# A change to a kernel

A Trainium2 kernel in Tile. Each change is traced through the code before it is run; then its result is given, and at the end why.

## The inputs

From the reference program:

~~~python
D_MODEL = 1024
BATCH = 1
SEQ = 512
DEPTH = 1
CHUNK = 64
NORM_EPS = 1e-6
A_WIDTH = D_MODEL // 2
A_EXPAND = 128
A_HEADS = A_WIDTH // A_EXPAND
A_DV = A_WIDTH // A_HEADS
B_HEADS = 4
B_DK = 64
B_DV = 2 * B_DK
B_QK = B_HEADS * B_DK
B_V = B_HEADS * B_DV
ROPE_BASE = 10000.0
C_HEADS = 4
C_DK = 64
C_DV = 128
C_QK = C_HEADS * C_DK
C_V = C_HEADS * C_DV
GK_RANK = 16
GK_NORMALIZER = 16.0
N_BRANCHES = 3
SPLIT_SIZES = (A_WIDTH, A_WIDTH, A_WIDTH, A_WIDTH,
               B_QK, B_QK, B_V, B_V,
               C_QK, C_QK, C_V, C_V, GK_RANK,
               N_BRANCHES * D_MODEL)
PROJ_WIDTH = int(sum(SPLIT_SIZES))
SPLIT_POINTS = tuple(int(s) for s in np.cumsum(SPLIT_SIZES)[:-1])
FFN_HIDDEN = ((8 * D_MODEL + 3 * 256 - 1) // (3 * 256)) * 256
kernel_name = "hybrid_hgrn2_retnet_gla_gated_trunk"
_drawn_inputs = setup_inputs
def setup_inputs(seed: int = 0) -> dict:
    key = jax.random.key(seed)
    ks = jax.random.split(key, 17)
    f32 = jnp.float32
    nrm = jax.random.normal
    return {
        "x": nrm(ks[0], (BATCH, SEQ, D_MODEL), f32),
        "norm_mix": 1.0 + 0.02 * nrm(ks[1], (DEPTH, D_MODEL), f32),
        "w_in": nrm(ks[2], (DEPTH, D_MODEL, PROJ_WIDTH), f32) * D_MODEL ** -0.5,
        "lb_logits": 0.1 * nrm(ks[3], (DEPTH, A_WIDTH), f32),
        "w_gk_up": nrm(ks[4], (DEPTH, GK_RANK, C_QK), f32) * GK_RANK ** -0.5,
        "b_gk": 0.1 * nrm(ks[5], (DEPTH, C_QK), f32),
        "gn_a": 1.0 + 0.02 * nrm(ks[6], (DEPTH, A_DV), f32),
        "gn_c": 1.0 + 0.02 * nrm(ks[7], (DEPTH, C_DV), f32),
        "w_br_a": nrm(ks[8], (DEPTH, A_WIDTH, D_MODEL), f32) * A_WIDTH ** -0.5,
        "w_br_b": nrm(ks[9], (DEPTH, B_V, D_MODEL), f32) * B_V ** -0.5,
        "w_br_c": nrm(ks[10], (DEPTH, C_V, D_MODEL), f32) * C_V ** -0.5,
        "w_out": nrm(ks[11], (DEPTH, D_MODEL, D_MODEL), f32) * D_MODEL ** -0.5,
        "norm_ffn": 1.0 + 0.02 * nrm(ks[12], (DEPTH, D_MODEL), f32),
        "w_ffn_gate": nrm(ks[13], (DEPTH, D_MODEL, FFN_HIDDEN), f32) * D_MODEL ** -0.5,
        "w_ffn_up": nrm(ks[14], (DEPTH, D_MODEL, FFN_HIDDEN), f32) * D_MODEL ** -0.5,
        "w_ffn_down": nrm(ks[15], (DEPTH, FFN_HIDDEN, D_MODEL), f32) * FFN_HIDDEN ** -0.5,
        "norm_final": 1.0 + 0.02 * nrm(ks[16], (D_MODEL,), f32),
    }
def setup_inputs(seed=0):
    import zlib
    import numpy as np
    out = dict(_drawn_inputs(seed))
    spreads = {}
    factors = {'b_gk': 3.937, 'gn_a': 8.0, 'gn_c': 8.0, 'norm_ffn': 4.331, 'norm_final': 2.857}
    for name, (base, spread) in spreads.items():
        noise = np.random.default_rng([zlib.crc32(name.encode()), seed]).standard_normal(out[name].shape)
        drawn = base * np.exp(spread * noise) if base else spread * noise
        out[name] = __import__('jax').numpy.asarray(drawn.astype(out[name].dtype))
    for name, factor in factors.items():
        out[name] = (out[name] * factor).astype(out[name].dtype)
    return out
~~~

## The kernel

This version passes the check below. Lines that stand in the diff are not repeated here, as marked.

~~~python
import math
from contextlib import ExitStack
import concourse.bass as bass
import concourse.tile as tile
from concourse import mybir
from concourse._compat import with_exitstack
F32 = mybir.dt.float32
F32R = mybir.dt.float32r
U32 = mybir.dt.uint32
AF = mybir.ActivationFunctionType
ALU = mybir.AluOpType
P = 128
L = 512
D = 1024
KT = D // P
NT = L // P
FFN = 2816
FT = FFN // P
EPS = 1e-6
SIZES = (512, 512, 512, 512, 256, 256, 512, 512, 256, 256, 512, 512, 16, 3072)
NAMES = ("a_q", "a_f", "a_i", "a_g", "b_q", "b_k", "b_v", "b_g", "c_q", "c_k", "c_v", "c_g", "c_r", "gates")
OFF = {}
_o = 0
for _n, _s in zip(NAMES, SIZES):
    OFF[_n] = _o
# ... lines 26 to 32 stand in the diff
def trunk_kernel(ctx: ExitStack, tc: tile.TileContext, xT, vecs, w_main, w_v, w_r, w_gk, w_br, w_out, w_gu,
                 w_down, masks, diag, rot, out):
    nc = tc.nc
# ... lines 36 to 43 stand in the diff
    def temp(shape=(P, L), dtype=F32, name="t"):
        return tpool.tile(list(shape), dtype, tag="t", name=name)
    def psj(shape=(P, L)):
# ... lines 47 to 67 stand in the diff
        return (hi[:, :sz].rearrange("p (k n) -> p k n", n=n), lo[:, :sz].rearrange("p (k n) -> p k n", n=n))
    def mm3(ps, ah, al, bh, bl, start, stop):
# ... lines 70 to 78 stand in the diff
            lo = xpool.tile([P, L], F32R, tag=f"xl{kt}", name=f"xl{kt}")
            xw = temp(name="xw")
            nc.vector.tensor_scalar(xw, xs, col(wcol + kt), None, op0=ALU.mult)
# ... lines 82 to 136 stand in the diff
    lbe = cpool.tile([P, 4], F32, tag="lbe", name="lbe")
    lbr = cpool.tile([P, 4], F32, tag="lbr", name="lbr")
    lgt = vec[:, V_LB:V_LB + 4]
    nc.vector.tensor_tensor(lbe, lgt, lgt, op=ALU.subtract)
    nc.scalar.activation(lbe, lbe, AF.Exp)
    nc.vector.reciprocal(lbr, lbe)
    nc.vector.tensor_tensor(lbr, lbr, lbe, op=ALU.mult)
# ... lines 144 to 153 stand in the diff
            v = slot(name="v")
            nc.scalar.activation(v, pss[t], AF.Copy, scale=rcol[:, t:t + 1])
            vs.append(v)
        return vs
    vA = vevac(psA)
    def silu_q(ps, dst):
        z = temp(name="z")
        nc.vector.tensor_tensor(z, ps, R, op=ALU.mult)
        s = temp(name="sg")
        nc.scalar.activation(s, z, AF.Sigmoid)
        nc.gpsimd.tensor_tensor(dst, z, s, op=ALU.mult)
    unitsA = []
    for h in range(4):
        q, k, f = slot(name="qa"), slot(name="ka"), slot(name="fa")
        silu_q(proj(CH["a_q"] + h), q)
        ps = proj(CH["a_f"] + h)
        z = temp(name="z")
        nc.vector.tensor_tensor(z, ps, R, op=ALU.mult)
        s = temp(name="sp")
        nc.scalar.activation(s, z, AF.Sigmoid)
        nc.gpsimd.tensor_scalar(f, s, oml[:, h:h + 1], lbc[:, h:h + 1], op0=ALU.mult, op1=ALU.add)
        s2 = temp(name="sn")
# ... lines 176 to 218 stand in the diff
                            nc.tensor.matmul(ps[:, b, :], lhsT=k[sl, 2 * b * P:(2 * b + 1) * P],
                                             rhs=q[sl, (2 * b + 1) * P:(2 * b + 2) * P], start=True, stop=True)
                        nc.scalar.copy(pt2, ps)
                    else:
                        ps = psm((P, 2, 2 * P))
                        for b in range(2):
                            nc.tensor.matmul(ps[:, b, :], lhsT=k[sl, b * P:(b + 1) * P], rhs=q[sl, 2 * P:],
# ... lines 226 to 233 stand in the diff
                    qv = q.rearrange("p (b two h) -> p b two h", two=2, h=half)[:, :, 1, :]
                    kv = k.rearrange("p (b two h) -> p b two h", two=2, h=half)[:, :, 0, :]
                    nc.vector.tensor_tensor(qv, qv, cv[:, :, 0:1].to_broadcast([P, nb, half]), op=ALU.mult)
                    nc.vector.tensor_tensor(kv, kv, cv[:, :, 1:2].to_broadcast([P, nb, half]), op=ALU.mult)
                    if m < L // 2:
                        new = tt[:, off:off + nb]
                        nc.vector.tensor_tensor(new, cv[:, :, 0], cv[:, :, 1], op=ALU.mult)
# ... lines 241 to 247 stand in the diff
        ps = psm()
        for t in range(NT):
            nc.tensor.matmul(ps[:, t * P:(t + 1) * P], lhsT=vs[t][:, hs], rhs=ptd[:, t, :], start=t == 0, stop=False)
        for b in range(2):
            nc.tensor.matmul(ps[:, (2 * b + 1) * P:(2 * b + 2) * P], lhsT=vs[2 * b][:, hs], rhs=pt2[:, b, :],
                             start=False, stop=False)
# ... lines 254 to 295 stand in the diff
                else:
                    t = temp(name="mt")
# ... lines 298 to 406 stand in the diff
        xr = temp(name="xres")
        nc.scalar.dma_start(xr, xT[:, dt, :])
        ps = psj()
        for kt in range(KT):
            mm3(ps, wh[:, kt, :], wl[:, kt, :], mh[kt], ml[kt], kt == 0, kt == KT - 1)
        h = slot(name="hT")
# ... lines 413 to 420 stand in the diff
        for g in range(2):
            wh, wl = wload(w_gu[g, ft], KT, P)
            ps = psj()
            for kt in range(KT):
                mm3(ps, wh[:, kt, :], wl[:, kt, :], xh[kt], xl[kt], kt == 0, kt == KT - 1)
            pss.append(ps)
        z = temp(name="fz")
        nc.vector.tensor_tensor(z, pss[0], R2, op=ALU.mult)
        nc.scalar.activation(z, z, AF.Silu)
# ... lines 430 to 457 stand in the diff
    f32 = np.float32
    def cols(v):
        return v.reshape(-1, P).T
    def tiled(w):
        k, n = w.shape
        return w.reshape(k // P, P, n // P, P).transpose(2, 1, 0, 3)
    x = a["x"][0]
    w_in = a["w_in"][0]
    sec = {n: w_in[:, OFF[n]:OFF[n] + s] for n, s in zip(NAMES, SIZES)}
    def evenodd(w):
        w = w.reshape(D, 4, 32, 2)
        return np.concatenate([w[..., 0].reshape(D, P), w[..., 1].reshape(D, P)], axis=1)
    main = np.concatenate([tiled(w) for w in (sec["a_q"], sec["a_f"], sec["a_g"], evenodd(sec["b_q"]),
                                              evenodd(sec["b_k"]), sec["b_g"], sec["c_q"], sec["c_k"], sec["c_g"],
                                              sec["gates"])])
    w_v = np.stack([sec[n].reshape(4, 2, P, L).transpose(0, 2, 1, 3) for n in ("a_i", "b_v", "c_v")])
    w_r = sec["c_r"].reshape(KT, P, 16).transpose(1, 0, 2)
    w_br = np.stack([a[n][0].reshape(4, P, 4, 2, P).transpose(2, 1, 3, 0, 4) for n in ("w_br_a", "w_br_b", "w_br_c")])
# ... lines 476 to 484 stand in the diff
    lg = np.log(1.0 - 2.0 ** (-5.0 - np.arange(4, dtype=np.float64)))
    pos = np.arange(L, dtype=np.float64) - L // 2
    dq = np.exp(lg[:, None] * pos[None, :])[:, None, :]
    dk = np.exp(-lg[:, None] * pos[None, :])[:, None, :] * 64 ** -0.5
    rot = np.stack([(np.cos(ang) * dq).reshape(P, L), (np.sin(ang) * dq).reshape(P, L),
                    (np.cos(ang) * dk).reshape(P, L), (np.sin(ang) * dk).reshape(P, L)]).astype(f32)
    return {
        "xT": x.reshape(L, KT, P).transpose(2, 1, 0),
        "vecs": vecs,
        "w_main": main.reshape(NCHUNK, P, D),
        "w_v": w_v.reshape(3, 4, P, 1024),
        "w_r": w_r,
        "w_gk": a["w_gk_up"][0],
        "w_br": w_br.reshape(3, 4, P, 1024),
        "w_out": tiled(a["w_out"][0]).reshape(KT, P, D),
        "w_gu": np.stack([tiled(a["w_ffn_gate"][0]), tiled(a["w_ffn_up"][0])]).reshape(2, FT, P, D),
        "w_down": tiled(a["w_ffn_down"][0]),
        "masks": masks,
        "diag": diag,
        "rot": rot,
    }
def kernel(**inputs):
    import numpy as _np
    import concourse.bacc as _bacc
    import concourse.tile as _tile
    from concourse import mybir as _mybir
    from concourse.bass_utils import run_bass_kernel_spmd as _run
    nc = _bacc.Bacc("TRN2", target_bir_lowering=False, num_devices=1)
    arrays, args = {}, []
    for name, a in _layout(inputs).items():
        a = _np.ascontiguousarray(a)
        arrays[f"in_{name}_dram"] = a
        args.append(nc.dram_tensor(f"in_{name}_dram", a.shape, _mybir.dt.from_np(a.dtype), kind="ExternalInput").ap())
    args.append(nc.dram_tensor("out_0_dram", (KT, P, L), F32, kind="ExternalOutput").ap())
    with _tile.TileContext(nc) as tc:
        trunk_kernel(tc, *args)
    r = _run(nc, [arrays], core_ids=[0])
    got = r.results[0]["out_0_dram"]
    return _np.ascontiguousarray(got.reshape(D, L).T).reshape(1, L, D)
~~~

## The check

Each version is built for the chip and then run in the instruction-level simulator with its race detector on. The run must end, and the outputs must be finite and agree with the reference within bounds. A version can fail by a data race, a semaphore race, a deadlock, NaN or inf, wrong values, a read of memory that it has not written, or a refusal by the build. The simulator fills memory that was never written with NaN and refuses most reads of bytes that still belong to an earlier tile. Tile gives a tile its slot at its first write; tiles of one tag take their slots in the order in which the code first writes them, while other ready work may be reordered; a deadlock over slots is found when the kernel is built. The race detector takes semaphore waits and drains, with what follows from them, as order. Queue order serves between TensorE's matmuls and transposes, except in the row-tile case below; on another engine it does not order a compute instruction's write after an earlier compute instruction's read, whatever the distance. It also counts as data races, when nothing orders them, two engines on one PSUM bank and 32-partition quadrant, reads included; two matmuls from different row tiles of one tiling mode into one bank and quadrant; and two Pool instructions in which different Q7 cores both read or both write the same 16 partitions, the cores being counted from each operand's start partition. A wait on an engine's compute instruction covers its earlier compute instructions. Most reads of SBUF or PSUM bytes last written under another tensor's name are refused, padding included.

## Change 1, to the kernel above

~~~diff
--- before.py
+++ after.py
@@ -26,7 +26,7 @@
     _o += _s
 CH = {"a_q": 0, "a_f": 4, "a_g": 8, "b_q": 12, "b_k": 14, "b_g": 16, "c_q": 20, "c_k": 22, "c_g": 24, "gates": 28}
 NCHUNK = 52
-LEVELS = (2, 4, 8, 16, 32)
+LEVELS = (2, 4, 8, 16, 32, 64)
 V_NMIX, V_NFFN, V_NFIN, V_LB, V_BGK, V_GNA, V_GNC = 0, 8, 16, 24, 28, 30, 31
 NVEC = 32
 @with_exitstack
@@ -36,8 +36,10 @@
     cpool = ctx.enter_context(tc.tile_pool(name="cpool", bufs=1))
     xpool = ctx.enter_context(tc.tile_pool(name="xpool", bufs=1))
     wpool = ctx.enter_context(tc.tile_pool(name="wpool", bufs=3))
-    tpool = ctx.enter_context(tc.tile_pool(name="tpool", bufs=8))
-    spool = ctx.enter_context(tc.tile_pool(name="spool", bufs=56))
+    tpool = ctx.enter_context(tc.tile_pool(name="tpool", bufs=9))
+    spool = ctx.enter_context(tc.tile_pool(name="spool", bufs=44))
+    mix = ExitStack()
+    mpool = mix.enter_context(tc.tile_pool(name="mpool", bufs=2))
     psp = ctx.enter_context(tc.tile_pool(name="psp", bufs=4, space=bass.MemoryType.PSUM))
     def slot(shape=(P, L), dtype=F32, name="s"):
         return spool.tile(list(shape), dtype, tag="s", name=name)
@@ -47,21 +49,13 @@
         return psp.tile(list(shape), F32, tag="pj", name="pj", bufs=4)
     def psm(shape=(P, L)):
         return psp.tile(list(shape), F32, tag="pm", name="pm", bufs=4)
-    ones = cpool.tile([P, P], F32, tag="ones", name="ones")
-    nc.vector.memset(ones, 1.0)
-    epsc = cpool.tile([P, 1], F32, tag="epsc", name="epsc")
-    nc.vector.memset(epsc, EPS)
-    vec = cpool.tile([P, NVEC], F32, tag="vec", name="vec")
-    nc.scalar.dma_start(vec, vecs)
-    def col(i):
-        return vec[:, i:i + 1]
     def split(raw, hi, lo):
         nc.scalar.copy(hi, raw)
         nc.vector.tensor_tensor(lo, raw, hi.bitcast(F32), op=ALU.subtract)
     def wload(src, kt, n):
         raw = wpool.tile([P, 1024], F32, tag="wraw", name="wraw", bufs=3)
         hi = wpool.tile([P, 1024], F32R, tag="whi", name="whi", bufs=3)
-        lo = wpool.tile([P, 1024], F32R, tag="wlo", name="wlo", bufs=2)
+        lo = wpool.tile([P, 1024], F32R, tag="wlo", name="wlo", bufs=3)
         sz = kt * n
         nc.sync.dma_start(raw[:, :sz], src)
         split(raw[:, :sz], hi[:, :sz], lo[:, :sz])
@@ -70,9 +64,34 @@
         nc.tensor.matmul(ps, lhsT=ah, rhs=bh, start=start, stop=False)
         nc.tensor.matmul(ps, lhsT=ah, rhs=bl, start=False, stop=False)
         nc.tensor.matmul(ps, lhsT=al, rhs=bh, start=False, stop=stop)
-    def load_split(srcs, wcol, squares):
+    vec = cpool.tile([P, NVEC], F32, tag="vec", name="vec")
+    nc.scalar.dma_start(vec, vecs)
+    ones = cpool.tile([P, P], F32, tag="ones", name="ones")
+    nc.vector.memset(ones, 1.0)
+    mhalf = cpool.tile([P, NT], F32, tag="mhalf", name="mhalf")
+    nc.vector.memset(mhalf, -0.5)
+    def col(i):
+        return vec[:, i:i + 1]
+    def sumsq(ps, sq, first, last):
+        for t in range(NT):
+            nc.tensor.matmul(ps[:, t:t + 1], lhsT=sq[:, t * P:(t + 1) * P], rhs=ones[:, 0:1],
+                             start=first and t == 0, stop=last and t == NT - 1)
+    def rroot(ps, n, r):
+        nt = ps.shape[1]
+        m = tpool.tile([P, nt], F32, tag="rm", name="rm", bufs=2)
+        nc.vector.tensor_scalar(m, ps, 1.0 / n, EPS, op0=ALU.mult, op1=ALU.add)
+        nc.gpsimd.tensor_tensor(r, m, mhalf[:, :nt], op=ALU.pow)
+    def bcast(r):
+        nt = r.shape[1]
+        rb = temp((P, nt, P), name="rb")
+        nc.vector.tensor_copy(rb, r[:, :, None].to_broadcast([P, nt, P]))
+        ps = psm((P, nt * P))
+        for t in range(nt):
+            nc.tensor.matmul(ps[:, t * P:(t + 1) * P], lhsT=rb[:, t, :], rhs=dg[:, 0, :], start=True, stop=True)
+        return ps
+    def load_split(srcs, wcol):
         his, los = [], []
-        S = temp(name="ssum")
+        ps = psm((P, NT))
         for kt in range(KT):
             xs = srcs(kt)
             hi = xpool.tile([P, L], F32R, tag=f"xh{kt}", name=f"xh{kt}")
@@ -82,55 +101,48 @@
             split(xw, hi, lo)
             his.append(hi)
             los.append(lo)
-            if kt == 0:
-                nc.scalar.activation(S, xs, AF.Square)
-            else:
-                sq = temp(name="sq")
-                nc.scalar.activation(sq, xs, AF.Square)
-                nc.gpsimd.tensor_tensor(S, S, sq, op=ALU.add)
-        return his, los, S
-    def rnorm(S, tag):
-        ps = psm()
-        nc.tensor.matmul(ps, lhsT=ones, rhs=S, start=True, stop=True)
-        sd = temp(name="sd")
-        nc.scalar.activation(sd, ps, AF.Sqrt, bias=epsc, scale=1.0 / D)
-        R = xpool.tile([P, L], F32, tag=tag, name=tag)
-        nc.vector.reciprocal(R, sd)
-        return R
+            sq = temp(name="sq")
+            nc.scalar.activation(sq, xs, AF.Square)
+            sumsq(ps, sq, kt == 0, kt == KT - 1)
+        return his, los, ps
     def xsrc(kt):
         t = temp(name="xraw")
         eng = nc.scalar if kt % 2 else nc.sync
         eng.dma_start(t, xT[:, kt, :])
         return t
-    xh, xl, S1 = load_split(xsrc, V_NMIX, None)
+    w0 = wload(w_v[0, 0], 2, L)
+    xh, xl, ss1 = load_split(xsrc, V_NMIX)
+    dg = cpool.tile([P, 2, P], F32, tag="dg", name="dg")
+    nc.scalar.dma_start(dg, diag)
+    mk = mpool.tile([P, len(LEVELS), 2 * P], U32, tag="mk", name="mk", bufs=1)
+    nc.scalar.dma_start(mk, masks)
     def proj(ch):
         wh, wl = wload(w_main[ch], KT, P)
         ps = psj()
         for kt in range(KT):
             mm3(ps, wh[:, kt, :], wl[:, kt, :], xh[kt], xl[kt], kt == 0, kt == KT - 1)
         return ps
-    def vproj(i):
+    def vproj(i, pre=None):
         pss = [psj() for _ in range(NT)]
         for c in range(4):
-            wh, wl = wload(w_v[i, c], 2, L)
-            for t in range(NT):
-                for k in range(2):
-                    kt = 2 * c + k
-                    s = slice(t * P, (t + 1) * P)
-                    ps = pss[t]
-                    st, sp = kt == 0, kt == KT - 1
-                    nc.tensor.matmul(ps, lhsT=xh[kt][:, s], rhs=wh[:, k, :], start=st, stop=False)
-                    nc.tensor.matmul(ps, lhsT=xl[kt][:, s], rhs=wh[:, k, :], start=False, stop=False)
-                    nc.tensor.matmul(ps, lhsT=xh[kt][:, s], rhs=wl[:, k, :], start=False, stop=sp)
-        return pss
-    psA = vproj(0)
-    R = rnorm(S1, "R")
-    rc_ps = psm((P, NT))
-    for t in range(NT):
-        nc.tensor.matmul(rc_ps[:, t:t + 1], lhsT=S1[:, t * P:(t + 1) * P], rhs=ones[:, 0:1], start=True, stop=True)
+            wh, wl = pre if pre is not None and c == 0 else wload(w_v[i, c], 2, L)
+            order = [(t, k) for t in range(NT) for k in range(2)] if c else [(t, k) for k in range(2) for t in range(NT)]
+            for t, k in order:
+                kt = 2 * c + k
+                s = slice(t * P, (t + 1) * P)
+                ps = pss[t]
+                st, sp = kt == 0, kt == KT - 1
+                nc.tensor.matmul(ps, lhsT=xh[kt][:, s], rhs=wh[:, k, :], start=st, stop=False)
+                nc.tensor.matmul(ps, lhsT=xl[kt][:, s], rhs=wh[:, k, :], start=False, stop=False)
+                nc.tensor.matmul(ps, lhsT=xh[kt][:, s], rhs=wl[:, k, :], start=False, stop=sp)
+            if c < 3:
+                yield None
+        yield pss
+    (psA,) = [p for p in vproj(0, w0) if p is not None]
     rcol = cpool.tile([P, NT], F32, tag="rcol", name="rcol")
-    nc.scalar.activation(rcol, rc_ps, AF.Sqrt, bias=epsc, scale=1.0 / D)
-    nc.vector.reciprocal(rcol, rcol)
+    rroot(ss1, D, rcol)
+    R = xpool.tile([P, L], F32, tag="R", name="R")
+    nc.scalar.copy(R, bcast(rcol))
     lbc = cpool.tile([P, 4], F32, tag="lbc", name="lbc")
     oml = cpool.tile([P, 4], F32, tag="oml", name="oml")
     omk = cpool.tile([P, 4], F32, tag="omk", name="omk")
@@ -144,10 +156,6 @@
     nc.vector.tensor_tensor(lbc, lbr, lbr, op=ALU.subtract)
     nc.vector.tensor_scalar(oml, lbc, -1.0, 1.0, op0=ALU.mult, op1=ALU.add)
     nc.vector.tensor_scalar(omk, oml, 128 ** -0.5, None, op0=ALU.mult)
-    mk = cpool.tile([P, len(LEVELS) + 1, P], U32, tag="mk", name="mk")
-    nc.scalar.dma_start(mk, masks)
-    dg = cpool.tile([P, 2, P], F32, tag="dg", name="dg")
-    nc.scalar.dma_start(dg, diag)
     def vevac(pss):
         vs = []
         for t in range(NT):
@@ -176,43 +184,51 @@
         nc.scalar.activation(s2, z, AF.Sigmoid, scale=-1.0)
         nc.gpsimd.tensor_scalar(k, s2, omk[:, h:h + 1], None, op0=ALU.mult)
         unitsA.append((q, k, f, [(h, slice(0, P))]))
-    def gated(units):
-        res = {}
+    full = slice(0, P)
+    def gated(units, res):
         for q, k, f, heads in units:
             for h, _ in heads:
-                res[h] = (slot((P, NT, P), name="ptd"), slot((P, 2, P), name="pt2"), slot((P, 2, 2 * P), name="pt5"))
-        def tiles(q, k, sl, ps, rows, cols):
-            for t in range(NT):
-                nc.tensor.matmul(ps[rows, t, cols], lhsT=k[sl, t * P + rows.start:t * P + rows.stop],
-                                 rhs=q[sl, t * P + cols.start:t * P + cols.stop], start=True, stop=True)
-        full = slice(0, P)
+                res[h] = (mpool.tile([P, NT, P], F32, tag="pt0", name="ptd"),
+                          mpool.tile([P, 2, P], F32, tag="pt2", name="pt2"),
+                          mpool.tile([P, 2, 2 * P], F32, tag="pt1", name="pt5"))
+                ptd = res[h][0]
         for q, k, f, heads in units:
             for h, sl in heads:
                 ps = psm((P, NT, P))
-                tiles(q, k, sl, ps, full, full)
+                for t in range(NT):
+                    ts = slice(t * P, (t + 1) * P)
+                    nc.tensor.matmul(ps[:, t, :], lhsT=k[sl, ts], rhs=q[sl, ts], start=True, stop=True)
                 nc.vector.tensor_tensor(res[h][0], ps, dg[:, 0:1, :].to_broadcast([P, NT, P]), op=ALU.mult)
         tot = []
         for q, k, f, heads in units:
             nc.vector.tensor_tensor(q, q, f, op=ALU.mult)
-            tot.append((temp(name="tot"), f[:, :]))
+            tot.append((tpool.tile([P, L], F32, tag="tot", name="tot", bufs=2), f[:, :]))
+        yield
         m = 2
         off = 0
         while m <= L:
-            for u, (q, k, f, heads) in enumerate(units):
+            half = m // 2
+            nb = L // m
+            for q, k, f, heads in units:
                 for h, sl in heads:
                     ptd, pt2, pt5 = res[h]
-                    if m <= 32:
-                        ps = psm((P, NT, P))
-                        tiles(q, k, sl, ps, full, full)
-                        lv = LEVELS.index(m)
-                        nc.vector.copy_predicated(ptd, mk[:, lv:lv + 1, :].to_broadcast([P, NT, P]), ps)
-                    elif m <= P:
-                        for b in range(P // m):
-                            rows = slice(b * m, b * m + m // 2)
-                            cols = slice(b * m + m // 2, b * m + m)
-                            ps = psm((P, NT, P))
-                            tiles(q, k, sl, ps, rows, cols)
-                            nc.scalar.copy(ptd[rows, :, cols], ps[rows, :, cols])
+                    if m <= P:
+                        n = P // m
+                        rows = full if m < P else slice(0, half)
+                        ps = psm((P, 2 * P))
+                        for t in range(NT):
+                            rhs = q[sl, t * P:(t + 1) * P].rearrange("p (b two h) -> p b two h", two=2, h=half)[:, :, 1, :]
+                            nc.tensor.matmul(ps[rows, t * 64:(t + 1) * 64].rearrange("p (b h) -> p b h", h=half),
+                                             lhsT=k[sl, t * P + rows.start:t * P + rows.stop], rhs=rhs,
+                                             start=True, stop=True)
+                        dst = ptd.rearrange("p t i -> p (t i)")[rows].rearrange(
+                            "p (b two h) -> p b two h", two=2, h=half)[:, :, 1, :]
+                        src = ps[rows].rearrange("p (b h) -> p b h", h=half)
+                        if m < P:
+                            mask = mk[:, LEVELS.index(m), :].rearrange("p (b h) -> p b h", h=half)
+                            nc.vector.copy_predicated(dst, mask, src)
+                        else:
+                            nc.scalar.copy(dst, src)
                     elif m == 2 * P:
                         ps = psm((P, 2, P))
                         for b in range(2):
@@ -226,8 +242,6 @@
                                              start=True, stop=True)
                         nc.scalar.copy(pt5, ps)
             if m < L:
-                half = m // 2
-                nb = L // m
                 for u, (q, k, f, heads) in enumerate(units):
                     tt, cur = tot[u]
                     cv = cur.rearrange("p (b two) -> p b two", two=2)
@@ -241,7 +255,7 @@
                         tot[u] = (tt, new)
                 off += nb
             m *= 2
-        return res
+            yield
     def pv_gated(pts, vs, h):
         ptd, pt2, pt5 = pts
         hs = slice(h * P, (h + 1) * P)
@@ -254,42 +268,46 @@
         for b in range(2):
             nc.tensor.matmul(ps[:, 2 * P:], lhsT=vs[b][:, hs], rhs=pt5[:, b, :], start=False, stop=b == 1)
         return ps
-    def head_out(ps, gn, gch):
+    def head_out(ps, gn, g, o, h):
         sq = temp(name="osq")
         nc.scalar.activation(sq, ps, AF.Square)
-        ss = psm()
-        nc.tensor.matmul(ss, lhsT=ones, rhs=sq, start=True, stop=True)
-        sd = temp(name="osd")
-        nc.scalar.activation(sd, ss, AF.Sqrt, bias=epsc, scale=1.0 / P)
-        rr = temp(name="orr")
-        nc.vector.reciprocal(rr, sd)
-        o1 = temp(name="o1")
+        ss = psm((P, NT))
+        sumsq(ss, sq, True, True)
+        r = tpool.tile([P, NT], F32, tag="hr", name="hr", bufs=2)
+        rroot(ss, P, r)
+        yield
+        rb = bcast(r)
         if gn is None:
-            nc.vector.tensor_tensor(o1, ps, rr, op=ALU.mult)
+            nc.vector.tensor_tensor(g, g, rb, op=ALU.mult)
         else:
-            nc.vector.scalar_tensor_tensor(o1, ps, gn, rr, op0=ALU.mult, op1=ALU.mult)
-        pg = proj(gch)
-        gg = temp(name="gg")
-        silu_q(pg, gg)
-        nc.gpsimd.tensor_tensor(o1, o1, gg, op=ALU.mult)
+            nc.vector.scalar_tensor_tensor(g, g, gn, rb, op0=ALU.mult, op1=ALU.mult)
+        nc.vector.tensor_tensor(g, g, ps, op=ALU.mult)
         oh, ol = slot(dtype=F32R, name="oh"), slot(dtype=F32R, name="ol")
-        split(o1, oh, ol)
-        return oh, ol
+        split(g, oh, ol)
+        o[h] = (oh, ol)
+        yield
+    def mixer_gated(units, vs, gn, gs, o):
+        step = 2 if len(units) == 4 else 1
+        for u in range(0, len(units), step):
+            pts = {}
+            yield from gated(units[u:u + step], pts)
+            for h in sorted(pts):
+                yield from head_out(pv_gated(pts[h], vs, h), gn, gs[h], o, h)
     mrg = [None] * KT
+    mh, ml = [None] * KT, [None] * KT
     def branch(bi, os, last):
-        mh, ml = [], []
         for dt2 in range(KT // 2):
             wb = wload(w_br[bi, dt2], 8, P)
             for j in range(2):
                 dt = 2 * dt2 + j
                 pg = proj(CH["gates"] + bi * KT + dt)
-                pb = psj()
-                for kt in range(4):
-                    mm3(pb, wb[0][:, 4 * j + kt, :], wb[1][:, 4 * j + kt, :], os[kt][0], os[kt][1], kt == 0, kt == 3)
                 z = temp(name="gz")
                 nc.vector.tensor_tensor(z, pg, R, op=ALU.mult)
                 sg = temp(name="gs")
                 nc.scalar.activation(sg, z, AF.Sigmoid)
+                pb = psj()
+                for kt in range(4):
+                    mm3(pb, wb[0][:, 4 * j + kt, :], wb[1][:, 4 * j + kt, :], os[kt][0], os[kt][1], kt == 0, kt == 3)
                 if mrg[dt] is None:
                     mrg[dt] = slot(name="mrg")
                     nc.vector.tensor_tensor(mrg[dt], pb, sg, op=ALU.mult)
@@ -298,109 +316,139 @@
                     nc.vector.tensor_tensor(t, pb, sg, op=ALU.mult)
                     nc.gpsimd.tensor_tensor(mrg[dt], mrg[dt], t, op=ALU.add)
                 if last:
-                    a, b = slot(dtype=F32R, name="mh"), slot(dtype=F32R, name="ml")
-                    split(mrg[dt], a, b)
-                    mh.append(a)
-                    ml.append(b)
-        return mh, ml
-    def mixer_gated(units, vs, gn, gch):
-        os = [None] * 4
-        step = 2 if len(units) == 4 else 1
-        for u in range(0, len(units), step):
-            us = units[u:u + step]
-            pts = gated(us)
-            for h in sorted(pts):
-                os[h] = head_out(pv_gated(pts[h], vs, h), gn, gch + h)
-        return os
-    oA = mixer_gated(unitsA, vA, col(V_GNA), CH["a_g"])
-    wr_raw = cpool.tile([P, KT, 16], F32, tag="wrr", name="wrr")
-    wr_h = cpool.tile([P, KT, 16], F32R, tag="wrh", name="wrh")
-    wr_l = cpool.tile([P, KT, 16], F32R, tag="wrl", name="wrl")
-    nc.scalar.dma_start(wr_raw, w_r)
-    split(wr_raw, wr_h, wr_l)
-    psr = psj((16, L))
-    for kt in range(KT):
-        mm3(psr, wr_h[:, kt, :], wr_l[:, kt, :], xh[kt], xl[kt], kt == 0, kt == KT - 1)
-    cr = temp((16, L), name="cr")
-    nc.vector.tensor_tensor(cr, psr, R[:16, :], op=ALU.mult)
-    gkw = cpool.tile([16, 2 * P], F32, tag="gkw", name="gkw")
-    nc.scalar.dma_start(gkw, w_gk)
+                    mh[dt], ml[dt] = slot(dtype=F32R, name="mh"), slot(dtype=F32R, name="ml")
+                    split(mrg[dt], mh[dt], ml[dt])
+                yield
+    gA, gB, gC = {}, {}, {}
+    def gproj(name, g):
+        for h in range(4):
+            g[h] = slot(name="gg")
+            silu_q(proj(CH[name] + h), g[h])
+            yield
     unitsC = []
-    for j in range(2):
-        q, k, f = slot(name="qc"), slot(name="kc"), slot(name="fc")
-        ps = psm()
-        nc.tensor.matmul(ps, lhsT=gkw[:, j * P:(j + 1) * P], rhs=cr, start=True, stop=True)
-        z = temp(name="gkz")
-        nc.vector.tensor_scalar(z, ps, col(V_BGK + j), None, op0=ALU.add)
-        ab = temp(name="gka")
-        nc.scalar.activation(ab, z, AF.Abs)
-        nc.scalar.activation(ab, ab, AF.Exp, scale=-1.0)
-        nc.scalar.activation(ab, ab, AF.Ln, bias=ones[:, 0:1])
-        nc.vector.scalar_tensor_tensor(z, z, 0.0, ab, op0=ALU.min, op1=ALU.subtract)
-        nc.scalar.activation(f, z, AF.Exp, scale=1.0 / 16.0)
-        ps = proj(CH["c_q"] + j)
-        nc.vector.scalar_tensor_tensor(q, ps, 64 ** -0.5, R, op0=ALU.mult, op1=ALU.mult)
-        ps = proj(CH["c_k"] + j)
-        nc.vector.tensor_tensor(k, ps, R, op=ALU.mult)
-        unitsC.append((q, k, f, [(2 * j, slice(0, 64)), (2 * j + 1, slice(64, P))]))
-    vC = vevac(vproj(2))
-    oC = mixer_gated(unitsC, vC, col(V_GNC), CH["c_g"])
-    branch(0, oA, False)
-    rt = []
-    for j in range(4):
-        t = slot(name="rot")
-        nc.scalar.dma_start(t, rot[j])
-        rt.append(t)
+    vC = []
+    def c_in():
+        wr_raw = temp((P, KT, 16), name="wrr")
+        wr_h = temp((P, KT, 16), F32R, name="wrh")
+        wr_l = temp((P, KT, 16), F32R, name="wrl")
+        nc.scalar.dma_start(wr_raw, w_r)
+        gkw = temp((16, 2 * P), name="gkw")
+        nc.scalar.dma_start(gkw, w_gk)
+        split(wr_raw, wr_h, wr_l)
+        psr = psj((16, L))
+        for kt in range(KT):
+            mm3(psr, wr_h[:, kt, :], wr_l[:, kt, :], xh[kt], xl[kt], kt == 0, kt == KT - 1)
+        cr = temp((16, L), name="cr")
+        nc.vector.tensor_tensor(cr, psr, R[:16, :], op=ALU.mult)
+        yield
+        zs = []
+        for j in range(2):
+            q, k, f = slot(name="qc"), slot(name="kc"), slot(name="fc")
+            unitsC.append((q, k, f, [(2 * j, slice(0, 64)), (2 * j + 1, slice(64, P))]))
+            ps = psj()
+            nc.tensor.matmul(ps, lhsT=gkw[:, j * P:(j + 1) * P], rhs=cr, start=True, stop=True)
+            z = temp(name="gkz")
+            nc.vector.tensor_scalar(z, ps, col(V_BGK + j), None, op0=ALU.add)
+            ab = temp(name="gka")
+            nc.scalar.activation(ab, z, AF.Abs)
+            nc.scalar.activation(ab, ab, AF.Exp, scale=-1.0)
+            nc.scalar.activation(ab, ab, AF.Ln, bias=ones[:, 0:1])
+            nc.vector.scalar_tensor_tensor(z, z, 0.0, ab, op0=ALU.min, op1=ALU.subtract)
+            nc.scalar.activation(f, z, AF.Exp, scale=1.0 / 16.0)
+        for j in range(2):
+            q, k, f, _ = unitsC[j]
+            ps = proj(CH["c_q"] + j)
+            nc.vector.scalar_tensor_tensor(q, ps, 64 ** -0.5, R, op0=ALU.mult, op1=ALU.mult)
+            yield
+            ps = proj(CH["c_k"] + j)
+            nc.vector.tensor_tensor(k, ps, R, op=ALU.mult)
+            yield
+        for p in vproj(2):
+            if p is not None:
+                vC.extend(vevac(p))
+            yield
     qk = []
-    for n, name in ((0, "b_q"), (2, "b_k")):
-        z = []
-        for j in range(2):
-            ps = proj(CH[name] + j)
-            t = temp(name="rz")
-            nc.vector.tensor_tensor(t, ps, R, op=ALU.mult)
-            z.append(t)
-        dst = [slot(name="qb") for _ in range(2)]
-        for j in range(2):
-            a, b, c = temp(name="ra"), temp(name="rb"), temp(name="rc")
-            nc.gpsimd.tensor_tensor(a, z[0], rt[n + j], op=ALU.mult)
-            nc.vector.tensor_tensor(b, z[1], rt[n + 1 - j], op=ALU.mult)
-            nc.vector.tensor_tensor(c, a, b, op=ALU.add if j else ALU.subtract)
-            for h in range(4):
-                r = (h % 2) * 64 + j * 32
-                nc.gpsimd.dma_start(dst[h // 2][r:r + 32, :], c[h * 32:h * 32 + 32, :])
-        qk.append(dst)
-    qB, kB = qk
     vB = []
-    for t, ps in enumerate(vproj(1)):
-        s = tpool.tile([P, 4], F32, tag="vsum", name="vsum", bufs=2)
-        nc.vector.tensor_reduce(s, ps.rearrange("p (h v) -> p h v", h=4), axis=mybir.AxisListType.X, op=ALU.add)
-        nc.vector.tensor_scalar(s, s, rcol[:, t:t + 1], -1.0 / P, op0=ALU.mult, op1=ALU.mult)
-        v = slot(name="vb")
+    def b_in():
+        rt = []
+        for j in range(4):
+            t = mpool.tile([P, L], F32, tag=f"rot{j}", name="rot", bufs=1)
+            nc.scalar.dma_start(t, rot[j])
+            rt.append(t)
+        for n, name in ((0, "b_q"), (2, "b_k")):
+            z = []
+            for j in range(2):
+                ps = proj(CH[name] + j)
+                t = temp(name="rz")
+                nc.vector.tensor_tensor(t, ps, R, op=ALU.mult)
+                z.append(t)
+                yield
+            dst = [slot(name="qb") for _ in range(2)]
+            for j in range(2):
+                a, b, c = temp(name="ra"), temp(name="rb"), temp(name="rc")
+                nc.gpsimd.tensor_tensor(a, z[0], rt[n + j], op=ALU.mult)
+                nc.vector.tensor_tensor(b, z[1], rt[n + 1 - j], op=ALU.mult)
+                nc.vector.tensor_tensor(c, a, b, op=ALU.add if j else ALU.subtract)
+                for h in range(4):
+                    r = (h % 2) * 64 + j * 32
+                    nc.gpsimd.dma_start(dst[h // 2][r:r + 32, :], c[h * 32:h * 32 + 32, :])
+            qk.append(dst)
+        for p in vproj(1):
+            if p is not None:
+                for t, ps in enumerate(p):
+                    s = tpool.tile([P, 4], F32, tag="vsum", name="vsum", bufs=2)
+                    nc.vector.tensor_reduce(s, ps.rearrange("p (h v) -> p h v", h=4), axis=mybir.AxisListType.X,
+                                            op=ALU.add)
+                    nc.vector.tensor_scalar(s, s, rcol[:, t:t + 1], -1.0 / P, op0=ALU.mult, op1=ALU.mult)
+                    v = slot(name="vb")
+                    for h in range(4):
+                        hs = slice(h * P, (h + 1) * P)
+                        nc.scalar.activation(v[:, hs], ps[:, hs], AF.Identity, bias=s[:, h:h + 1],
+                                             scale=rcol[:, t:t + 1])
+                    vB.append(v)
+            yield
+    def mixer_b(o):
+        qB, kB = qk
         for h in range(4):
+            sl = slice((h % 2) * 64, (h % 2) * 64 + 64)
+            q, k = qB[h // 2], kB[h // 2]
             hs = slice(h * P, (h + 1) * P)
-            nc.scalar.activation(v[:, hs], ps[:, hs], AF.Identity, bias=s[:, h:h + 1], scale=rcol[:, t:t + 1])
-        vB.append(v)
-    oB = []
-    for h in range(4):
-        sl = slice((h % 2) * 64, (h % 2) * 64 + 64)
-        q, k = qB[h // 2], kB[h // 2]
-        hs = slice(h * P, (h + 1) * P)
-        pts = []
-        for t in range(NT):
-            n = L - t * P
-            ps = psm((P, n))
-            nc.tensor.matmul(ps, lhsT=k[sl, t * P:(t + 1) * P], rhs=q[sl, t * P:], start=True, stop=True)
-            pt = slot((P, n), name="ptb")
-            nc.vector.tensor_tensor(pt[:, :P], ps[:, :P], dg[:, 1, :], op=ALU.mult)
-            if n > P:
-                nc.scalar.copy(pt[:, P:], ps[:, P:])
-            pts.append(pt)
-        po = psm()
-        for t in range(NT):
-            nc.tensor.matmul(po[:, t * P:], lhsT=vB[t][:, hs], rhs=pts[t], start=t == 0, stop=t == NT - 1)
-        oB.append(head_out(po, None, CH["b_g"] + h))
-    branch(2, oC, False)
-    mh, ml = branch(1, oB, True)
+            pts = []
+            for t in range(NT):
+                n = L - t * P
+                ps = psm((P, n))
+                nc.tensor.matmul(ps, lhsT=k[sl, t * P:(t + 1) * P], rhs=q[sl, t * P:], start=True, stop=True)
+                pt = mpool.tile([P, n], F32, tag=f"pt{t}", name="ptb")
+                nc.vector.tensor_tensor(pt[:, :P], ps[:, :P], dg[:, 1, :], op=ALU.mult)
+                if n > P:
+                    nc.scalar.copy(pt[:, P:], ps[:, P:])
+                pts.append(pt)
+                if t == 1:
+                    yield
+            yield
+            po = psm()
+            for t in range(NT):
+                nc.tensor.matmul(po[:, t * P:], lhsT=vB[t][:, hs], rhs=pts[t], start=t == 0, stop=t == NT - 1)
+            yield from head_out(po, None, gB[h], o, h)
+    def weave(mains, side, rate):
+        acc = 0.0
+        done = False
+        for g in mains:
+            for _ in g:
+                acc += rate
+                while acc >= 1.0:
+                    acc -= 1.0
+                    if not done and next(side, StopIteration) is StopIteration:
+                        done = True
+        for _ in side:
+            pass
+    oA, oB, oC = [None] * 4, [None] * 4, [None] * 4
+    weave([gproj("a_g", gA), c_in(), b_in()], mixer_gated(unitsA, vA, col(V_GNA), gA, oA), 1.35)
+    weave([gproj("c_g", gC), gproj("b_g", gB), branch(0, oA, False)], mixer_gated(unitsC, vC, col(V_GNC), gC, oC), 1.75)
+    weave([branch(2, oC, False)], mixer_b(oB), 2.0)
+    for _ in branch(1, oB, True):
+        pass
+    mix.close()
     hT = []
     def hsrc(dt):
         wh, wl = wload(w_out[dt], KT, P)
@@ -413,8 +461,12 @@
         nc.vector.tensor_tensor(h, ps, xr, op=ALU.add)
         hT.append(h)
         return h
-    xh, xl, S2 = load_split(hsrc, V_NFFN, None)
-    R2 = rnorm(S2, "R")
+    xh, xl, ss2 = load_split(hsrc, V_NFFN)
+    rc2 = cpool.tile([P, NT], F32, tag="rc2", name="rc2")
+    rroot(ss2, D, rc2)
+    R2 = xpool.tile([P, L], F32, tag="R", name="R2")
+    nc.scalar.copy(R2, bcast(rc2))
+    hpool = ctx.enter_context(tc.tile_pool(name="hpool", bufs=12))
     hid = []
     for ft in range(FT):
         pss = []
@@ -430,28 +482,51 @@
         nc.gpsimd.tensor_tensor(z, z, R2, op=ALU.mult)
         hr = temp(name="hr")
         nc.vector.tensor_tensor(hr, pss[1], z, op=ALU.mult)
-        a, b = slot(dtype=F32R, name="hh"), slot(dtype=F32R, name="hl")
+        a = slot(dtype=F32R, name="hh")
+        b = hpool.tile([P, L], F32R, tag="h", name="hl") if ft < 12 else slot(dtype=F32R, name="hl")
         split(hr, a, b)
         hid.append((a, b))
-    S3 = temp(name="ssum")
+    HW = L // 2
+    ss3 = [psm((P, 2)) for _ in range(2)]
+    r3 = [cpool.tile([P, 2], F32, tag=f"r3{i}", name=f"r3{i}") for i in range(2)]
+    parts = ((0, 8), (8, 15), (15, 22))
+    def residual(ps, dt, half):
+        cs = slice(half * HW, half * HW + HW)
+        nc.vector.tensor_tensor(hT[dt][:, cs], ps, hT[dt][:, cs], op=ALU.add)
+        sq = temp((P, HW), name="sq")
+        nc.scalar.activation(sq, hT[dt][:, cs], AF.Square)
+        for t in range(2):
+            nc.tensor.matmul(ss3[half][:, t:t + 1], lhsT=sq[:, t * P:(t + 1) * P], rhs=ones[:, 0:1],
+                             start=dt == 0 and t == 0, stop=dt == KT - 1 and t == 1)
     for dt in range(KT):
-        ps = psj()
-        for lo, hi in ((0, 8), (8, 15), (15, 22)):
+        ws = []
+        last = dt == KT - 1
+        if not last:
+            ps = psj()
+        for lo, hi in parts:
             wh, wl = wload(w_down[dt, :, lo:hi, :], hi - lo, P)
-            for kt in range(lo, hi):
-                mm3(ps, wh[:, kt - lo, :], wl[:, kt - lo, :], hid[kt][0], hid[kt][1], kt == 0, kt == FT - 1)
-        nc.vector.tensor_tensor(hT[dt], ps, hT[dt], op=ALU.add)
-        if dt == 0:
-            nc.scalar.activation(S3, hT[dt], AF.Square)
-        else:
-            sq = temp(name="sq")
-            nc.scalar.activation(sq, hT[dt], AF.Square)
-            nc.gpsimd.tensor_tensor(S3, S3, sq, op=ALU.add)
-    R3 = rnorm(S3, "R")
-    for dt in range(KT):
-        y = temp(name="y")
-        nc.vector.scalar_tensor_tensor(y, hT[dt], col(V_NFIN + dt), R3, op0=ALU.mult, op1=ALU.mult)
-        (nc.scalar if dt % 2 else nc.sync).dma_start(out[dt], y)
+            ws.append((wh, wl))
+            if not last:
+                for kt in range(lo, hi):
+                    mm3(ps, wh[:, kt - lo, :], wl[:, kt - lo, :], hid[kt][0], hid[kt][1], kt == 0, kt == FT - 1)
+        if not last:
+            for half in range(2):
+                residual(ps[:, half * HW:half * HW + HW], dt, half)
+            continue
+        for half in range(2):
+            cs = slice(half * HW, half * HW + HW)
+            ps = psj((P, HW))
+            for (lo, hi), (wh, wl) in zip(parts, ws):
+                for kt in range(lo, hi):
+                    mm3(ps, wh[:, kt - lo, :], wl[:, kt - lo, :], hid[kt][0][:, cs], hid[kt][1][:, cs],
+                        kt == 0, kt == FT - 1)
+            residual(ps, dt, half)
+            rroot(ss3[half], D, r3[half])
+            rb = bcast(r3[half])
+            for d in range(KT):
+                y = temp((P, HW), name="y")
+                nc.vector.scalar_tensor_tensor(y, hT[d][:, cs], col(V_NFIN + d), rb, op0=ALU.mult, op1=ALU.mult)
+                (nc.scalar if d % 2 else nc.sync).dma_start(out[d, :, cs], y)
 def _layout(inp):
     import numpy as np
     a = {k: np.asarray(v) for k, v in inp.items()}
@@ -476,9 +551,11 @@
     vecs = np.concatenate([cols(a["norm_mix"][0]), cols(a["norm_ffn"][0]), cols(a["norm_final"]),
                            cols(a["lb_logits"][0]), cols(a["b_gk"][0]), cols(a["gn_a"][0]), cols(a["gn_c"][0])], axis=1)
     jj, ii = np.meshgrid(np.arange(P), np.arange(P), indexing="ij")
-    masks = np.zeros((P, len(LEVELS) + 1, P), np.uint32)
+    masks = np.zeros((P, len(LEVELS), 2 * P), np.uint32)
     for n, m in enumerate(LEVELS):
-        masks[:, n, :] = (jj // m == ii // m) & (jj % m < m // 2) & (ii % m >= m // 2)
+        sel = (jj // m == ii // m) & (jj % m < m // 2)
+        sel = sel.reshape(P, P // m, 2, m // 2)[:, :, 1, :].reshape(P, 64)
+        masks[:, n, :] = np.tile(sel, (1, NT))
     diag = np.stack([(jj == ii), (jj <= ii)], axis=1).astype(f32)
     inv = (f32(1.0) / (f32(10000.0) ** np.linspace(0.0, 1.0, 32, dtype=f32))).astype(f32)
     ang = (np.arange(L, dtype=f32)[None, :] * inv[:, None]).astype(f32).astype(np.float64)
~~~

### Trace

1. The hunks, in order.
 - `LEVELS` gains 64.
 - Pools: `tpool` 9, `spool` 44, new `mpool` under its own `mix` stack, `wlo` 3 buffers.
 - `sumsq`, `rroot` (Pool `pow`) and `bcast` replace `rnorm`. `load_split` now sums squares in a `pm` bank.
 - `vproj` becomes a generator. `w0` is loaded early, and `dg` and `mk` move up.
 - `gated` packs the odd halves into `(P, 2P)` PSUM, with packed masks.
 - `head_out`, `mixer_gated`, `branch`, `gproj`, `c_in`, `b_in` and `mixer_b` are generators run by `weave`.
 - `mix.close()` comes before the output projection, and `hpool` (12) opens before the FFN.
 - The tail is split into halves with `ss3` and `r3`. `_layout` packs the masks.

2. SBUF total, in bytes per partition.
 - `spool` 44·2048 = 90112. `xpool` 17·2048 = 34816. `wpool` 9·4096 = 36864.
 - `tpool` 9·2048 + `tot` 2·2048 = 22528, plus `rm`, `hr` and `vsum` at 192 with 32-byte padding.
 - `mpool`: `mk` 6·256·4 = 6144, `pt0` 4096, `pt1` 4096 (the gated tile is the larger), `pt2` 2048, `pt3` 1024, `rot` 8192, so 25600.
 - `cpool`: 128+512+32+32+160+1024+32+64 = 1984.
 - The sum is 212096. The Trainium skill's SBUF page gives about 208 KiB usable, about 212,800. It fits with about 700 bytes left. `hpool` needs 24576, below the 25600 released by `mix.close()`. PSUM is 4 `pj` + 4 `pm` = 8 banks.

3. Do 44 `s` slots suffice in program order?
 - Before the weave: `vA` 4 + unitsA 12 = 16.
 - Weave 1 has 4+9+8 = 21 main yields, and 21·1.35 = 28.35. The side has two pairs of 10+4 = 28 steps. Late peak: `vA` 4, pair two 6, `gA` 2, `oA` 4, unitsC 6, `vC` 4, `qk` 4, `vB` 4 = 34.
 - Weave 2 starts at 26, to which `gC` and `gB` add at most 8. At main step 13: `oA` 8, `vC` 4, `qk` 4, `vB` 4, `gC` 2, `gB` 4, `oC` 4, `mrg` 5, unit 3 = 38.
 - Branch 1: `oB` 8, `mrg` 8, `mh`/`ml` 16 = 32.
 - FFN: `hT` 8 + `hh` 22 + `hl` 10 = 40. The other 12 `hl` are in `hpool`. All are below 44.

4. Are generator values present when read? `gs[h]` is first read after ten `gated` yields. Side step 11 falls at main yield 9 in weave 1 and at 7 in weave 2 (7·1.75 = 12.25). `gA` and `gC` are filled by yield 4. `unitsC` is empty before weave 1, but `mixer_gated(unitsC, ...)` is called only for weave 2, after `c_in` finished. `vC`, `qk` and `vB` are filled in weave 1, and `gB` in weave 2. `for _ in side: pass` drains each mixer before its `o` is used.

5. Temp slots (9). `c_in` opens `wr_raw`, `wr_h`, `wr_l`, `gkw`, `cr`: five. `b_in` holds two `z` plus `a`, `b`, `c`, with `sq` or `rb` from the side: seven at most. `tot` has two buffers for at most two units. `mpool` pts are two deep, for two heads per `gated` call, and both heads' `pv_gated` precede the next call.

6. PSUM slots. `vproj` holds all four `pj` over its yields. Could the side ask for a `pj`? The side calls only `psm`: score tiles, `pv` output, `ss` and the `bcast` bank, two held at most in code order. `c_in` moved its `gkw` product to `psj`. No cycle appears. In the tail `ss3` holds two `pm` and `bcast` takes a third.

7. Weight tiles. The last `dt` keeps three `(wh, wl)` pairs in `ws`. `whi` has 3 buffers and `wlo` now has 3, so the third load does not wait on its own later reader. `w0` is held while nothing else calls `wload`.

8. Accumulation bits in `sumsq`. At kt=0, t=0 `start` is true, which clears the bank's bits over four quadrants. Columns 1 to 3 then write with clear bits and overwrite, and kt=1..7 add. The four matmuls of a step share `sq` and come in code order on TensorE. Each group has a bank of its own. `residual` does the same with t=0,1 in each `ss3` bank. `bcast` uses `start=True` on disjoint columns and accumulates nothing.

9. `bcast` values: `rb[p,t,j]` = r[p,t] and `dg[:,0,:]` is the identity, so out[j,i] = r[i,t], as needed. `dg` is loaded before the first call. `rroot` gives (ps/n + EPS)^-0.5. Its Pool instruction reads `m` and `mhalf`, both in SBUF, and VectorE does the PSUM read. The Trainium skill does not say whether Pool supports `pow`; no printed rule refuses it.

10. Packed levels.
 - m=2: h=1, rhs picks 64 odd columns per t, output columns t·64..t·64+63, mask 256 wide, destination b=256.
 - m=64: h=32, b=8 throughout.
 - m=128: `rows` 0..63, output 64 partitions, destination b=4, h=64, columns 64..127 of each block. That equals the old rows and columns.
 - The mask's `[:, :, 1, :]` gives ii % m ≥ m/2, and `np.tile` repeats it for four t. Unselected products are discarded by predication; decays only shrink `q` and `k`, so nothing overflows.
 - At m=128 only `ps[rows]` is read, and those bytes were written.

11. Row tiles. In unitsC the heads use partitions 0..63 and 64..127 as contraction rows. Could both enter one bank? Each head calls its own `psm`, and reuse of a bank waits for the evacuation of the previous tile. Closed.

12. Elementwise operands. `scalar_tensor_tensor(g, g, gn, rb)` and `tensor_tensor(g, g, ps)` have one PSUM tensor input each. Pool instructions start at partition 0, so cores keep their own partitions. All ptb bytes are written by the `[:P]` and `[P:]` parts before the matmul reads them.

13. Tail. Half 0 updates `hT[7]` columns 0..255; `r3[0]` then depends on all eight `dt`. The eight outputs of half 0 read columns already final, since dt 0..6 did both halves. Half 1 repeats this, and the DRAM slices are disjoint.

14. Pool closing. `mpool` opened after the other SBUF pools and before the PSUM pool, so among SBUF pools it closes last-in first. Whether the builder objects to closing it under an open PSUM pool is not in the printed lines. `hpool` tiles are wholly written by `split` before use.

15. Weighing. No wait, slot or value fault was found. The riskiest places are the margin of about 700 bytes, closed by the sum in step 2, and the `pow` on Pool. The riskiest new access is column 1 of `sumsq` with `start=False`, closed by `start=first and t == 0` in the same bank. The forecast is a pass, with a build refusal as the main alternative.

Verdict before the run: it passes the check (chance of passing: 82 in 100).

### Result

The version passed the check.

## Why change 1 passed

A near version deadlocked:

~~~text
DeadlockException: Deadlock detected!
Tile hl_5995 (needed by I-5997, InstTensorTensor from kernel.py::52) is waiting for a slot of tag 's' of pool 'spool' (bufs=47); all of that tag's slots are held by hT_4202, hT_4249, hT_4296, hT_4343, hT_4390, hT_4437, hT_4484, hT_4531, hh_4626, hh_4698, hh_4770, hh_4842, hh_4914, hh_4986, hh_5058, hh_5130, hh_5202, hh_5274, hh_5346, hh_5418, hh_5490, hh_5562, hh_5634, hh_5706, hh_5778, hh_5850, hh_5922, hh_5994, hl_4627, hl_4699, hl_4771, hl_4843, hl_4915, hl_4987, hl_5059, hl_5131, hl_5203, hl_5275, hl_5347, hl_5419, hl_5491, hl_5563, hl_5635, hl_5707, hl_5779, hl_5851, hl_5923.
[cut]
~~~

From that version to this one (the hunks that bear on the fault; 3 others are left out):

~~~diff
--- before.py
+++ after.py
@@ -38,5 +38,7 @@
     wpool = ctx.enter_context(tc.tile_pool(name="wpool", bufs=3))
     tpool = ctx.enter_context(tc.tile_pool(name="tpool", bufs=9))
-    spool = ctx.enter_context(tc.tile_pool(name="spool", bufs=47))
+    spool = ctx.enter_context(tc.tile_pool(name="spool", bufs=44))
+    mix = ExitStack()
+    mpool = mix.enter_context(tc.tile_pool(name="mpool", bufs=2))
     psp = ctx.enter_context(tc.tile_pool(name="psp", bufs=4, space=bass.MemoryType.PSUM))
     def slot(shape=(P, L), dtype=F32, name="s"):
@@ -113,5 +115,5 @@
     dg = cpool.tile([P, 2, P], F32, tag="dg", name="dg")
     nc.scalar.dma_start(dg, diag)
-    mk = cpool.tile([P, len(LEVELS), 2 * P], U32, tag="mk", name="mk")
+    mk = mpool.tile([P, len(LEVELS), 2 * P], U32, tag="mk", name="mk", bufs=1)
     nc.scalar.dma_start(mk, masks)
     def proj(ch):
@@ -187,7 +189,7 @@
         for q, k, f, heads in units:
             for h, _ in heads:
-                res[h] = (spool.tile([P, NT, P], F32, tag="ptd", name="ptd", bufs=2),
-                          spool.tile([P, 2, P], F32, tag="pt2", name="pt2", bufs=2),
-                          spool.tile([P, 2, 2 * P], F32, tag="pt5", name="pt5", bufs=2))
+                res[h] = (mpool.tile([P, NT, P], F32, tag="pt0", name="ptd"),
+                          mpool.tile([P, 2, P], F32, tag="pt2", name="pt2"),
+                          mpool.tile([P, 2, 2 * P], F32, tag="pt1", name="pt5"))
                 ptd = res[h][0]
         for q, k, f, heads in units:
@@ -371,5 +373,5 @@
         rt = []
         for j in range(4):
-            t = slot(name="rot")
+            t = mpool.tile([P, L], F32, tag=f"rot{j}", name="rot", bufs=1)
             nc.scalar.dma_start(t, rot[j])
             rt.append(t)
@@ -417,5 +419,5 @@
                 ps = psm((P, n))
                 nc.tensor.matmul(ps, lhsT=k[sl, t * P:(t + 1) * P], rhs=q[sl, t * P:], start=True, stop=True)
-                pt = slot((P, n), name="ptb")
+                pt = mpool.tile([P, n], F32, tag=f"pt{t}", name="ptb")
                 nc.vector.tensor_tensor(pt[:, :P], ps[:, :P], dg[:, 1, :], op=ALU.mult)
                 if n > P:
@@ -447,4 +449,5 @@
     for _ in branch(1, oB, True):
         pass
+    mix.close()
     hT = []
     def hsrc(dt):
@@ -464,4 +467,5 @@
     R2 = xpool.tile([P, L], F32, tag="R", name="R2")
     nc.scalar.copy(R2, bcast(rc2))
+    hpool = ctx.enter_context(tc.tile_pool(name="hpool", bufs=12))
     hid = []
     for ft in range(FT):
@@ -479,5 +483,6 @@
         hr = temp(name="hr")
         nc.vector.tensor_tensor(hr, pss[1], z, op=ALU.mult)
-        a, b = slot(dtype=F32R, name="hh"), slot(dtype=F32R, name="hl")
+        a = slot(dtype=F32R, name="hh")
+        b = hpool.tile([P, L], F32R, tag="h", name="hl") if ft < 12 else slot(dtype=F32R, name="hl")
         split(hr, a, b)
         hid.append((a, b))
~~~

The place that could most easily have broken is the FFN. `hid.append((a, b))` keeps every `hh` and `hl` until the `w_down` loop, and `hT` also lives to the end: 8 + 22 + 22 = 52 tiles of 2048 bytes.

The near version drew them all from tag `s` with 47 buffers. Its message lists 8 `hT`, 20 `hh` and 19 `hl`, exactly 47, and the twentieth `hl`, `hl_5995`, finds none free. No holder can be released before later code that is still to come.

Here `hpool.tile(...) if ft < 12 else slot(...)` moves 12 `hl` out, so `spool` holds 8 + 22 + 10 = 40 of 44.

The room comes from `mix.close()`: masks, rotations and score tiles sit in `mpool`, 25600 bytes, which ends before `hpool` takes 24576. While `mpool` is open the SBUF total is 212096 of about 212,800 bytes.

The deciding rule is in the code and the message: tiles of one tag live at once must not exceed its `bufs`. The skill's SBUF page supplies the space limit. Tile finds this deadlock while building, so nothing reaches a chip.

The trace in hindsight. The forecast was right. Step 3 decided it with "`hT` 8 + `hh` 22 + `hl` 10 = 40", and steps 2 and 14 placed the other 12 tiles.

Step 3 is false at "unit 3 = 38": `f` is last read at m = 2, so that point holds 37, and weave 2 peaks at 39 at main step 15, still below 44. Its weave 1 figure of 34 is false too: pair two's `f` tiles end at m = 2 and its `q` and `k` at m = 512, before `vB` is written, so that weave peaks at 28. Its 32 for branch 1 adds tiles that never live together, since each `mrg` ends at its `split`; the count there stays at 25 or below. All three errors overcount at their points, and the recounted peaks stay below 44, so the conclusion stands.

The byte total in step 2 recounts to 212096. The pass settles for the builder and simulator the margin of about 700 bytes, `pow` on Pool, and closing `mpool` under the open PSUM pool; the first two rested on a sum and on no printed refusal. The chip's behaviour was not run.

To carry over. When results of a loop are kept in a list for a later loop, count every tile alive at the loop's last trip against that tag's `bufs`. If tiles move to a pool opened later, after another has closed, also add up the bytes of each phase on its own.
